# Two-layer sequence model with retention, gated recurrence and expert lookup

A Trainium2 kernel in raw Bass, and a series of changes to it. Each change is traced through the code, then its result is given.

The sync engine streams weight blocks through the four slots of `raw`. The scalar engine copies each block outside the `ada` sections into a high half in `spl`, the vector engine subtracts to get the low half, and the tensor engine forms each product with a tile of such a block from three matmuls into the eight PSUM banks of `ps`. Each `norm` squares `x` into `h` pair by pair on the scalar engine, sums over partitions with matmuls against `ones`, and, except for the last, scales with modulation columns from `mod`, which the conditioning groups fill. The gpsimd engine loads constants and tables, spills and restores `x`, moves states, and stores the final `h` to `t["y"]`. The engines are ordered against each other by semaphores whose counts run through the whole program, so each wait names a total number of earlier increments.

## The inputs

The reference program's inputs, by name, type and shape:

~~~text
x_prompt: float32 [1, 256, 1024]
x_sample: float32 [8, 4, 1024]
state_ret: float32 [1, 8, 4, 128, 128]
state_conv: float32 [1, 8, 2, 512]
state_hgrn: float32 [1, 8, 8, 128, 128]
c_prompt: float32 [1, 1024]
c_sample: float32 [8, 1024]
ada_w: float32 [2, 1024, 6144]
ada_b: float32 [2, 6144]
norm_mix_g: float32 [2, 1024]
norm_ffn_g: float32 [2, 1024]
ab_w_in: float32 [1, 1024, 3584]
ret_norm_g: float32 [1, 4, 128]
conv_w: float32 [1, 3, 512]
ab_w_out: float32 [1, 1024, 1024]
hg_w_in: float32 [1, 1024, 4096]
hg_lower_bounds: float32 [2, 1024]
hg_norm_g: float32 [1, 8, 128]
hg_w_out: float32 [1, 1024, 1024]
peer_wq: float32 [2, 1024, 2048]
peer_keys: float32 [2, 8, 2, 128, 128]
peer_u: float32 [2, 16384, 1024]
peer_v: float32 [2, 16384, 1024]
final_norm_g: float32 [1024]
~~~

## The kernel

This version passes the check below. Parts that the changes do not touch are left out, as marked.

~~~python
from contextlib import ExitStack
import numpy as np
import concourse.bass as bass
from concourse import mybir
F32 = mybir.dt.float32
F32R = mybir.dt.float32r
U32 = mybir.dt.uint32
ALU = mybir.AluOpType
ACT = mybir.ActivationFunctionType
AX = mybir.AxisListType
P = 128
D_MODEL = 1024
KC = D_MODEL // P
T_PROMPT = 256
N_SEQ, L_SEQ = 8, 4
T_SAMPLE = N_SEQ * L_SEQ
T = T_PROMPT + T_SAMPLE
PAST_LEN = 2048
LAYERS = 2
RET_HEADS = 4
HG_HEADS = 8
PEER_HEADS = 8
TOPK = 16
N_KEYS = 128
LISTS = 2 * PEER_HEADS
EPS = 1e-6
LOWEST = -3.0e38
NS = N_SEQ + 2
TILES = [(0, P), (P, P), (T_PROMPT, T_SAMPLE)]
LEVELS = [64, 32, 16, 8, 4, 2, 1]
N_LEV = len(LEVELS)
SCALE = float(P) ** -0.5
PAIRS = KC // 2
RING = 4
HALF = D_MODEL // 2
ADA, AB_IN, OUT, WQ, EXP, HG_IN = 48, 28, 8, 16, 128, 32
ROWS = 512
SECTIONS = [("ada0a", 16), ("ab_in", AB_IN), ("ada0b", 32), ("ab_out", OUT), ("wq0", WQ), ("u0", EXP), ("ada1", ADA),
            ("v0", EXP), ("hg_in", HG_IN), ("hg_out", OUT), ("wq1", WQ), ("u1", EXP), ("v1", EXP)]
COUNT = dict(SECTIONS)
FIRST, SPLIT, LINEAR = {}, {}, {}
# ... lines 42 to 47 left out
FOLLOWED = {"ab_out": "wq0", "wq0": "u0", "v0": "hg_in", "hg_in": "hg_out", "hg_out": "wq1", "wq1": "u1", "u1": "v1"}
TOKENS = 24
LOG_GAMMA = np.log(1.0 - 2.0 ** (-5.0 - np.arange(RET_HEADS)))
# ... lines 51 to 54 left out
    def enter(self, i, per):
        self.base, self.local, self.i, self.per = self.base + self.local, 0, i, per
    def leave(self, times):
        assert self.local == self.per
        self.base, self.local, self.i = self.base + self.per * times, 0, None
    def count(self):
        self.local += 1
    def static(self):
        return self.base + self.local
    def at(self, more=0):
        v = self.base + self.local + more
        return v if self.i is None else self.i * self.per + v
def trunk(nc, t):
    with ExitStack() as ctx:
        def sb(name, shape, dt=F32):
            return ctx.enter_context(nc.sbuf_tensor(name, shape, dt))
        def sem(name):
            return ctx.enter_context(nc.semaphore(name))
# ... lines 73 to 85 left out
        ps = ctx.enter_context(nc.psum_tensor("ps", [P, 8, 512], F32))
# ... lines 87 to 180 left out
        ada_b = sb("ada_b", [P, LAYERS, ADA])
        norm_g = sb("norm_g", [P, 2 * LAYERS, KC])
        amp = sb("amp", [P, KC, NS])
        const_landed = sem("const_landed")
        c_landed, x_landed = sem("c_landed"), sem("x_landed")
        raw_landed = [sem(f"raw_landed{s}") for s in range(RING)]
        high_ready, low_ready, half_done = sem("high_ready"), sem("low_ready"), sem("half_done")
        lin_free = sem("lin_free")
        glue_full, glue_free = sem("glue_full"), sem("glue_free")
        chain = sem("chain")
        c_silu = sem("c_silu")
        ada_full = sem("ada_full")
        ada_row, ada_turned, ada_read = sem("ada_row"), sem("ada_turned"), sem("ada_read")
        x_ready = sem("x_ready")
        sq_ready, var_ready, std_ready = sem("sq_ready"), sem("var_ready"), sem("std_ready")
        h_ready, h_high, h_low = sem("h_ready"), sem("h_high"), sem("h_low")
        ret_tables = sem("ret_tables")
        roped_ready, qd_ready, vmask_ready = sem("roped_ready"), sem("qd_ready"), sem("vmask_ready")
        state_ready, state_stored = sem("state_ready"), sem("state_stored")
        sqo_ready, varo_ready, stdo_ready = sem("sqo_ready"), sem("varo_ready"), sem("stdo_ready")
        mixer_done, keys_landed = sem("mixer_done"), sem("keys_landed")
        x_spilled, x_back = sem("x_spilled"), sem("x_back")
        exped, picks_ready = sem("exped"), sem("picks_ready")
        first_ready, second_ready = sem("first_ready"), sem("second_ready")
        onehot_free = sem("onehot_free")
        apart_ready, apart_squared = sem("apart_ready"), sem("apart_squared")
        gate_free = sem("gate_free")
        gelu_ready, topk_done, choice_ready, w_ready = sem("gelu_ready"), sem("topk_done"), sem("choice_ready"), sem("w_ready")
        w_high, w_low = sem("w_high"), sem("w_low")
        hg_tables, keep_ready, log_ready, bound_in, bound_out = sem("hg_tables"), sem("keep_ready"), sem("log_ready"), sem("bound_in"), sem("bound_out")
        gates_ready, staged, s_updated = sem("gates_ready"), sem("staged"), sem("s_updated")
        s_landed, s_stored = [sem(f"s_landed{j}") for j in range(2)], [sem(f"s_stored{j}") for j in range(2)]
        tok_full, tok_out = sem("tok_full"), sem("tok_out")
        o_full, o_out = sem("o_full"), sem("o_out")
        diff_ready, fac_ready, x_lev_ready = sem("diff_ready"), sem("fac_ready"), sem("x_lev_ready")
        h_s1_ready, h_vm_ready = sem("h_s1_ready"), sem("h_vm_ready")
        y_ready, out_done = sem("y_ready"), sem("out_done")
        x_spill = t["x_spill"]
        block = ctx.enter_context(nc.Block())
        def section(eng, name, step, first=False, groups=None):
            n = COUNT[name] // RING
            lo, hi = groups or (0, n)
            if first:
                for s in range(RING):
                    step(lo, s)
                lo += 1
            end = hi - 1 if hi == n else hi
            if end > lo:
                with eng.Fori(lo, end) as i:
                    for s in range(RING):
                        step(i, s)
            if hi == n:
                for s in range(RING):
                    step(n - 1, s)
        def of_head(head, times, more):
            pair, j = head
            return pair * (2 * times) + (j * times + more)
# ... lines 238 to 243 left out
        def _(sp):
            def load(name, src, before=None, groups_before=0):
                def step(i, s):
                    if isinstance(i, int) and i == 0:
                        if before is not None and before.startswith("ada"):
                            sp.wait_ge(ada_full, 4 * groups_before + s - 3)
                        elif before is not None:
                            sp.wait_ge(low_ready, 2 * (SPLIT[before] + COUNT[before] + s - 3))
                    elif name.startswith("ada"):
                        sp.wait_ge(ada_full, i * 4 + (4 * groups_before + s - 3))
                    else:
                        sp.wait_ge(low_ready, i * 8 + 2 * (SPLIT[name] + s - 3))
                    sp.dma_start(raw[:, s, :], src[i * 4 + s]).then_inc(raw_landed[s], 16)
                section(sp, name, step, first=True)
            load("ada0a", t["ada_w"][0][0:16])
            load("ab_in", t["ab_w_in"], "ada0a", 4)
            load("ada0b", t["ada_w"][0][16:48], "ab_in", 4)
            load("ab_out", t["ab_w_out"], "ada0b", 12)
            load("wq0", t["peer_wq"][0], "ab_out")
            load("u0", t["peer_u"][0], "wq0")
            load("ada1", t["ada_w"][1], "u0", 12)
            load("v0", t["peer_v"][0], "ada1", 24)
            load("hg_in", t["hg_w_in"], "v0")
            load("hg_out", t["hg_w_out"], "hg_in")
            load("wq1", t["peer_wq"][1], "hg_out")
            load("u1", t["peer_u"][1], "wq1")
            load("v1", t["peer_v"][1], "u1")
        @block.gpsimd
        def _(pool):
            pool.dma_start(cs[:], t["c"]).then_inc(c_landed, 16)
            pool.dma_start(x, t["x"]).then_inc(x_landed, 16)
            for dst, src in ((ones[:], t["ones"]), (ident[:], t["ident"]), (iota[:], t["iota"]),
                             (ada_b[:], t["ada_b"]), (norm_g[:], t["norm_g"]), (small[:, 32:64], t["gains"])):
                pool.dma_start(dst, src).then_inc(const_landed, 16)
            for dst, src in ((cos_t, t["cos"]), (sin_t, t["sin"]), (swap, t["swap"]), (q_decay, t["q_decay"]),
                             (att_decay, t["att_decay"]), (att_decay_s[0:T_SAMPLE], t["att_decay_s"]),
# ... lines 280 to 282 left out
            def peer(l):
                pool.wait_ge(mixer_done, l + 1)
                pool.dma_start(keys, t["peer_keys"][l]).then_inc(keys_landed, 16)
                pool.wait_ge(x_ready, 2 * l + 1)
                pool.dma_start(x_spill, x).then_inc(x_spilled, 16)
                pool.wait_ge(choice_ready, l + 1)
                pool.wait_ge(gelu_ready, EXP * (l + 1))
                with pool.Fori(0, T // TOKENS) as i:
                    for g in range(TOKENS // 4):
                        n = i * (TOKENS // 4) + (T // 4 * l + g)
                        pool.wait_ge(second_ready, n + 1)
                        pool.tensor_tensor(apart[:, g % 2], iota[:, None, :].broadcast_to([P, 4, P]),
                                           choice[:, 1, bass.ds(i * TOKENS + 4 * g, 4)][:, :, None].broadcast_to([P, 4, P]),
                                           ALU.subtract).then_inc(apart_ready, 1)
                pool.wait_ge(half_done, 2 * (SPLIT[f"v{l}"] + KC + 1))
                pool.dma_start(x, x_spill).then_inc(x_back, 16)
            pool.wait_ge(state_ready, 1)
# ... lines 300 to 303 left out
            peer(0)
            pool.wait_ge(half_done, 2 * (SPLIT["v0"] + EXP))
            for dst, src in ((restart, t["restart"]), (lev_mask, t["lev_mask"]), (lev_masks[0:T_SAMPLE], t["lev_masks"]),
                             (h_seq_mask[0:T_SAMPLE], t["seq_mask"]), (bounds, t["bounds"])):
# ... lines 308 to 318 left out
                    pool.wait_ge(s_stored[j], pair * 16 + 16)
                    load_state((pair + 1, j), j)
            for j in range(2):
                store_state((HG_HEADS // 2 - 1, j), j)
            for j in range(2):
                pool.wait_ge(s_stored[j], 16 * (HG_HEADS // 2))
            pool.wait_ge(state_ready, 2)
            pool.dma_start(t["hg_p"], h_out).then_inc(state_stored, 16)
            peer(1)
            pool.wait_ge(y_ready, 1)
            pool.dma_start(t["y"], h).then_inc(out_done, 16)
            pool.wait_ge(out_done, 16)
            pool.wait_ge(state_stored, 16 * 5)
            pool.wait_ge(x_spilled, 32)
        @block.scalar
        def _(act):
            def high_half(number, group, slot, part):
                act.wait_ge(raw_landed[slot], (group + 1) * 16)
                if not (isinstance(number, int) and number < 2):
                    act.wait_ge(half_done, number * 2 + (part - 3))
                cols = slice(HALF * part, HALF * part + HALF)
                act.activation(spl[:, slot % 2, 0, cols], raw[:, slot, cols], ACT.Copy).then_inc(high_ready, 1)
            def high(number, group, slot):
                high_half(number, group, slot, 0)
                high_half(number, group, slot, 1)
            def split_high(name, i, s, ahead=1, parts=(0, 1)):
                if (nxt := after(name, i, s, ahead)) is not None:
                    for part in parts:
                        high_half(*nxt, (s + ahead) % 4, part)
            def read_out(name, reader, groups, first=False):
                if groups[0] == 0:
                    split_high(name, 0, 0)
                    split_high(name, 0, 0, ahead=2, parts=(0,))
                def step(i, s):
                    act.wait_ge(half_done, i * 8 + 2 * (SPLIT[name] + s + 1))
                    reader(i, s)
                    split_high(name, i, s, ahead=2, parts=(1,))
# ... lines 356 to 360 left out
            def cond_column(g):
                act.wait_ge(ada_turned, 2 * g + 2)
                for q in range(4):
                    c = 4 * g + q
                    ins = act.activation(mod[:, c, :], ps[:, g % 2, NS * q:NS * q + NS], ACT.Identity, bias=ada_b[:, 0, c:c + 1])
                ins.then_inc(ada_read, 2)
            def conditioning(groups):
                for g in groups:
                    cond_row(g)
                    if g > groups[0]:
                        cond_column(g - 1)
                cond_column(groups[-1])
# ... lines 373 to 375 left out
            def next_column(g, r, chunk):
                act.wait_ge(ada_turned, g * 2 + (r + 1))
                for q in range(2):
                    c = chunk + (2 * r + q)
                    ins = act.activation(mod[:, bass.ds(c, 1), :].rearrange("p a n -> p (a n)"), ps[:, 1, NS * q:NS * q + NS],
                                         ACT.Identity, bias=ada_b[:, 1, bass.ds(c, 1)])
                ins.then_inc(ada_read, 1)
            def copy_out(name, dst, func, groups, first=False):
                def reader(i, s):
                    act.activation(dst[:, bass.ds(i * 4 + s, 1), :], ps[:, s % 2:s % 2 + 1, 0:T], func).then_inc(lin_free, 1)
                read_out(name, reader, groups, first)
            def only_split(name):
                section(act, name, lambda i, s: split_high(name, i, s))
            def norm(j):
                if j == 0:
                    act.wait_ge(x_landed, 16)
                else:
                    act.wait_ge(x_ready, j)
                for c in range(PAIRS):
                    act.activation(h[:, 2 * c:2 * c + 2, :], x[:, 2 * c:2 * c + 2, :], ACT.Square).then_inc(sq_ready, 1)
                act.wait_ge(var_ready, j + 1)
                act.activation(rstd[:], rstd[:], ACT.Sqrt).then_inc(std_ready, 1)
            def high_input(k):
                for c in range(PAIRS):
                    act.wait_ge(h_ready, PAIRS * (k - 1) + c + 1)
                    act.activation(hs[:, 0, 2 * c:2 * c + 2, :], h[:, 2 * c:2 * c + 2, :], ACT.Copy).then_inc(h_high, 1)
            def peer(l):
                norm(2 * l + 1)
                high_input(3 * l + 3)
                act.wait_ge(state_stored, 64 if l == 0 else 80)
                copy_out(f"wq{l}", query, ACT.Copy, (0, WQ // 4))
                act.wait_ge(x_spilled, 16 * (l + 1))
                def expert_in(i, s):
                    act.activation(gates[:, bass.ds(i * 4 + s, 1), :], ps[:, s % 2:s % 2 + 1, 0:T], ACT.Gelu).then_inc(gelu_ready, 1)
                read_out(f"u{l}", expert_in, groups=(0, topk_row // 4))
                act.wait_ge(topk_done, l + 1)
                act.activation(rstd[:], rstd[:], ACT.Exp).then_inc(exped, 1)
                read_out(f"u{l}", expert_in, groups=(topk_row // 4, EXP // 4))
                if l == 0:
                    act.sem_inc(second_ready, 2)
                with act.Fori(0, T // TOKENS) as i:
                    for g in range(TOKENS // 4):
                        n = i * (TOKENS // 4) + (T // 4 * l + g)
                        act.wait_ge(apart_ready, n + 1)
                        act.activation(apart[:, g % 2], apart[:, g % 2].bitcast(F32), ACT.Square).then_inc(apart_squared, 1)
                        act.wait_ge(apart_squared, n + 1)
                        act.wait_ge(onehot_free, i * TOKENS + (T * l + 4 * g + 4))
                        act.activation(seconds[:, g % 2], apart[:, g % 2].bitcast(F32), ACT.Relu, bias=1.0, scale=-1.0).then_inc(second_ready, 1)
                        if l == 0:
                            if g in (2, 4):
                                next_column(i + 12, g // 2 - 1, i * 4)
                            if g in (0, 2):
                                next_row(i + 12, g // 2)
                if l == 0:
                    high(SPLIT["v0"], FIRST["v0"] // 4, 0)
                def weight_high(e, slot):
                    act.activation(hs[:, 0, bass.ds(slot, 1), :], gates[:, bass.ds(e, 1), :], ACT.Copy).then_inc(w_high, 1)
                act.wait_ge(w_ready, (T // 4) * (l + 1))
                weight_high(0, 0)
                def expert_out(i, s):
                    split_high(f"v{l}", i, s)
                    if not (isinstance(i, int) and 4 * i + s == EXP - 1):
                        act.wait_ge(half_done, i * 8 + 2 * (SPLIT[f"v{l}"] + s))
                        weight_high(i * 4 + (s + 1), (s + 1) % 2)
                section(act, f"v{l}", expert_out)
            act.wait_ge(c_landed, 16)
            act.activation(cs[:], cs[:], ACT.Silu).then_inc(c_silu, 1)
            norm(0)
            act.wait_ge(const_landed, 16 * 6)
            conditioning(range(4))
            high(0, FIRST["ab_in"] // 4, 0)
            high_input(1)
            copy_out("ab_in", proj0, ACT.Copy, (0, 3), first=True)
            copy_out("ab_in", proj0, ACT.Silu, (3, 4))
            copy_out("ab_in", proj0, ACT.Copy, (4, 7))
            conditioning(range(4, 9))
            act.wait_ge(sqo_ready, 1)
            act.activation(swapped[:, 0:RET_HEADS, :], h[:, 0:RET_HEADS, :], ACT.Square).then_inc(sqo_ready, 1)
            for hd in range(RET_HEADS):
                act.wait_ge(varo_ready, hd + 1)
                act.activation(roped[:, hd, :], roped[:, hd, :], ACT.Sqrt).then_inc(stdo_ready, 1)
            high_input(2)
            conditioning(range(9, 12))
            high(SPLIT["ab_out"], FIRST["ab_out"] // 4, 0)
            only_split("ab_out")
            peer(0)
            norm(2)
            high_input(4)
            copy_out("hg_in", proj1, ACT.Silu, (0, 2))
            copy_out("hg_in", proj1, ACT.Sigmoid, (2, 4))
            copy_out("hg_in", proj1, ACT.Copy, (4, 6))
            copy_out("hg_in", proj1, ACT.Silu, (6, 8))
            act.wait_ge(bound_in, 1)
# ... lines 469 to 513 left out
        def _(dve):
            chained, taken = Tally(), Tally()
            def link(ins):
                chained.count()
                ins.then_inc(chain, 1)
                dve.wait_ge(chain, chained.at())
            def product():
                bank = 2 + taken.static() % 4
# ... lines 522 to 524 left out
            def released():
                dve.wait_ge(glue_free, taken.at())
            def low(number, slot):
                for part in range(2):
                    dve.wait_ge(high_ready, number * 2 + (part + 1))
                    cols = slice(HALF * part, HALF * part + HALF)
                    dve.tensor_tensor(spl[:, slot % 2, 1, cols], raw[:, slot, cols],
                                      spl[:, slot % 2, 0, cols].bitcast(F32), ALU.subtract).then_inc(low_ready, 1)
            def split_low(name, i, s):
                if (nxt := after(name, i, s)) is not None:
                    low(nxt[0], (s + 1) % 4)
            def only_split(name, first=False, groups=None):
                section(dve, name, lambda i, s: split_low(name, i, s), first=first, groups=groups)
            def mean_root(j):
                s = product()
                dve.tensor_scalar(rstd[:], s[:, 0:T], 1.0 / D_MODEL, None, ALU.mult).then_inc(glue_free, 1)
                released()
                dve.tensor_scalar(rstd[:], rstd[:], EPS, None, ALU.add).then_inc(var_ready, 1)
                dve.wait_ge(std_ready, j + 1)
                link(dve.reciprocal(rstd[:], rstd[:]))
            def norm(j, k):
                part = 24 * (j % 2)
                if j == 0:
                    mean_root(j)
                    dve.wait_ge(ada_read, 2 * 4)
                    low(0, 0)
                gain = norm_g[:, j, :, None].broadcast_to([P, KC, NS])
                link(dve.tensor_scalar(amp[:], mod[:, part + 8:part + 16, :], 1.0, None, ALU.add))
                link(dve.tensor_tensor(amp[:], amp[:], gain, ALU.mult))
                if j > 0:
                    mean_root(j)
                by_seq = h[:, :, T_PROMPT:T].rearrange("p k (s j) -> p k s j", j=L_SEQ)
                for c in range(PAIRS):
                    pair = slice(2 * c, 2 * c + 2)
                    link(dve.tensor_tensor(h[:, pair, :], x[:, pair, :], rstd[:, None, :].broadcast_to([P, 2, T]), ALU.mult))
                    for n in (2 * c, 2 * c + 1):
                        dve.tensor_scalar(h[:, n, 0:T_PROMPT], h[:, n, 0:T_PROMPT], amp[:, n, 0:1], mod[:, part + n, 0:1],
                                          ALU.mult, ALU.add)
                        ins = dve.tensor_tensor(by_seq[:, n], by_seq[:, n], amp[:, n, 1:9, None].broadcast_to([P, N_SEQ, L_SEQ]), ALU.mult)
                    link(ins)
                    for n in (2 * c, 2 * c + 1):
                        ins = dve.tensor_tensor(by_seq[:, n], by_seq[:, n], mod[:, part + n, 1:9, None].broadcast_to([P, N_SEQ, L_SEQ]), ALU.add)
                    ins.then_inc(h_ready, 1)
                    if c > 0:
                        low_input(k, c - 1)
                low_input(k, PAIRS - 1)
            def low_input(k, c):
                dve.wait_ge(h_high, PAIRS * (k - 1) + c + 1)
                pair = slice(2 * c, 2 * c + 2)
                dve.tensor_tensor(hs[:, 1, pair, :], h[:, pair, :], hs[:, 0, pair, :].bitcast(F32), ALU.subtract).then_inc(h_low, 1)
            def add_to_x(k, k_static, bank, gate, freed, freed_value):
                xk = x[:, k, :] if k_static else x[:, bass.ds(k, 1), :]
                xk = xk if k_static else xk.rearrange("p a t -> p (a t)")
                if k_static:
                    gp, gsq = gate[:, k, 0:1], gate[:, k, 1:9]
                else:
                    gp = mod[:, bass.ds(k + gate, 1), 0:1].rearrange("p a t -> p (a t)")
                    gsq = mod[:, bass.ds(k + gate, 1), 1:9].rearrange("p a t -> p (a t)")
                dve.scalar_tensor_tensor(out=xk[:, 0:T_PROMPT], in0=bank[:, 0:T_PROMPT], scalar=gp,
                                         in1=xk[:, 0:T_PROMPT], op0=ALU.mult, op1=ALU.add)
                dve.tensor_tensor(samp_tmp, bank[:, T_PROMPT:T].rearrange("p (s j) -> p s j", j=L_SEQ),
                                  gsq[:, :, None].broadcast_to([P, N_SEQ, L_SEQ]), ALU.mult).then_inc(freed, 1)
                dve.wait_ge(freed, freed_value)
                xs = xk[:, T_PROMPT:T].rearrange("p (s j) -> p s j", j=L_SEQ)
                return dve.tensor_tensor(xs, xs, samp_tmp, ALU.add)
            def project_out(name, gate):
                def step(i, s):
                    split_low(name, i, s)
                    dve.wait_ge(half_done, i * 8 + 2 * (SPLIT[name] + s + 1))
                    ins = add_to_x(i * 4 + s, False, ps[:, s % 2, :], gate, lin_free, i * 4 + (LINEAR[name] + s + 1))
                    link(ins)
                for i in range(OUT // RING):
                    for s in range(RING):
                        step(i, s)
                dve.sem_inc(x_ready, 1)
            def retention():
                dve.wait_ge(ret_tables, 16 * 10)
                dve.wait_ge(lin_free, LINEAR["ab_out"])
                for c in range(2 * RET_HEADS):
                    s = product()
                    dve.tensor_tensor(swapped[:, c, :], s[:, 0:T], sin_t, ALU.mult).then_inc(glue_free, 1)
                link(dve.tensor_tensor(roped, proj0[:, 0:8, :], cos_t[:, None, :].broadcast_to([P, 8, T]), ALU.mult))
                released()
                dve.tensor_tensor(roped, roped, swapped, ALU.add).then_inc(roped_ready, 1)
                dve.wait_ge(roped_ready, 1)
                dve.tensor_tensor(qd, roped[:, 0:4, :], q_decay, ALU.mult).then_inc(qd_ready, 1)
# ... lines 611 to 895 left out
            def turn_picks(l):
                for c in range(2):
                    s = product()
                    dve.tensor_copy(choice[:, :, P * c:P * c + P], s[:, 0:3 * P].rearrange("p (q i) -> p q i", i=P)).then_inc(glue_free, 1)
                dve.wait_ge(picks_ready, l + 1)
                for q in range(3):
                    ins = dve.transpose(choice[:, q, T_PROMPT:T], pick_of[2][:, q, :])
# ... lines 903 to 926 left out
            def peer(l):
                norm(2 * l + 1, 3 * l + 3)
                only_split(f"wq{l}")
                dve.wait_ge(state_stored, 64 if l == 0 else 80)
                dve.tensor_copy(amp[:], mod[:, 40:48, :])
                group = topk(l)
                middle = topk_row // 4 + 1
                only_split(f"u{l}", groups=(group, middle))
                gate_picks(l)
                only_split(f"u{l}", groups=(middle, EXP // 4))
                turn_picks(l)
                dve.wait_ge(gelu_ready, EXP * (l + 1))
                weigh(l)
                if l == 0:
                    low(SPLIT["v0"], 0)
                def weight_low(e, slot):
                    dve.tensor_tensor(hs[:, 1, slot, :], gates[:, bass.ds(e, 1), :].rearrange("p a t -> p (a t)"),
                                      hs[:, 0, slot, :].bitcast(F32), ALU.subtract).then_inc(w_low, 1)
                dve.wait_ge(w_high, EXP * l + 1)
                weight_low(0, 0)
                def expert_out(i, s):
                    split_low(f"v{l}", i, s)
                    if not (isinstance(i, int) and 4 * i + s == EXP - 1):
                        dve.wait_ge(w_high, i * 4 + (EXP * l + s + 2))
                        weight_low(i * 4 + (s + 1), (s + 1) % 2)
                section(dve, f"v{l}", expert_out)
                dve.wait_ge(half_done, 2 * (SPLIT[f"v{l}"] + EXP))
                dve.wait_ge(x_back, 16 * (l + 1))
                for k in range(KC):
                    chained.count()
                    ins = add_to_x(k, True, ps[:, k, :], amp, chain, chained.at())
                    link(ins)
                dve.sem_inc(x_ready, 1)
            norm(0, 1)
            only_split("ab_in", first=True)
            retention()
            head_norm(RET_HEADS, roped[:, 0:RET_HEADS, :], proj0[:, 12:16, :], ret_gain, 0, 2)
            low(SPLIT["ab_out"], 0)
            dve.wait_ge(ada_read, 2 * 12)
            project_out("ab_out", 16)
            peer(0)
            dve.wait_ge(ada_read, 2 * 24)
            norm(2, 4)
            only_split("hg_in")
            hgrn()
            head_norm(HG_HEADS, proj1[:, 8:16, :], proj1[:, 24:32, :], hg_gain, RET_HEADS, 5)
            project_out("hg_out", 16)
            peer(1)
            mean_root(4)
            link(dve.tensor_tensor(h, x, rstd[:, None, :].broadcast_to([P, KC, T]), ALU.mult))
            dve.tensor_tensor(h, h, final_gain[:, :, None].broadcast_to([P, KC, T]), ALU.mult).then_inc(y_ready, 1)
        @block.tensor
        def _(pe):
            made = Tally()
            def bank():
                n = 2 + made.static() % 4
                if made.static() >= 4 or made.i is not None:
                    pe.wait_ge(glue_free, made.at(-3))
                made.count()
                return ps[:, n, :]
            def three(out, slot, cols, high, low, start, stop):
                pe.matmul(out, spl[:, slot, 0, cols], high, start=start, stop=False, skip_group_check=True)
                pe.matmul(out, spl[:, slot, 0, cols], low, start=False, stop=False, skip_group_check=True)
                return pe.matmul(out, spl[:, slot, 1, cols], high, start=False, stop=stop, skip_group_check=True)
            def linear(name, src, first=False, read=lin_free, read_before=None, groups=None, entry=None):
                m0 = LINEAR[name] if read_before is None else read_before
                def step(i, s):
                    if not (isinstance(i, int) and 4 * i + m0 + s < 2):
                        pe.wait_ge(read, i * 4 + (m0 + s - 1))
                    for k in range(KC):
                        if entry and s == 0 and k % 2 == 0:
                            pe.wait_ge(h_low, PAIRS * (entry - 1) + k // 2 + 1)
                        if k % 4 == 0:
                            pe.wait_ge(low_ready, i * 8 + (2 * (SPLIT[name] + s) + k // 4 + 1))
                        ins = three(ps[:, s % 2, 0:T], s % 2, slice(k * P, k * P + P), src[:, 0, k, :], src[:, 1, k, :],
                                    k == 0, k == KC - 1)
                        if k % 4 == 3:
                            ins.then_inc(half_done, 1)
                section(pe, name, step, first=first, groups=groups)
            def condition(out, group):
                for k in range(KC):
# ... lines 1008 to 1011 left out
                    if k % 2:
                        ins.then_inc(ada_full, 1)
            def condition_first(g, start=False):
                if g > 1:
                    pe.wait_ge(ada_row, 2 * (g - 1))
                condition(ps[0:NS, 6 + g % 2, :], (FIRST["ada0a"] // 4 + g) if g < 4 else (FIRST["ada0b"] // 4 + g - 4))
                if not start:
                    turn_first(g - 1)
            def turn_first(g):
                pe.wait_ge(ada_row, 2 * (g + 1))
                if g > 1:
                    pe.wait_ge(ada_read, 2 * (g - 1))
                for q in range(4):
                    ins = pe.matmul(ps[:, g % 2, NS * q:NS * q + NS], cond_rows[g % 2][:, P * q:P * q + P], ident[0:NS, 0:NS], start=True, stop=True)
                ins.then_inc(ada_turned, 2)
            def turn(g, r):
                pe.wait_ge(ada_row, g * 2 + (r + 1))
                pe.wait_ge(ada_read, g * 2 + r)
                for q in range(2):
                    ins = pe.matmul(ps[:, 1, NS * q:NS * q + NS], half_rows[:, P * q:P * q + P], ident[0:NS, 0:NS], start=True, stop=True)
                ins.then_inc(ada_turned, 1)
            def sum_squares(src, j):
                s = bank()
                for k in range(KC):
                    if k % 2 == 0:
                        pe.wait_ge(sq_ready, PAIRS * j + k // 2 + 1)
                    ins = pe.matmul(s[:, 0:T], ones[:], src[:, k, :], start=k == 0, stop=k == KC - 1)
                ins.then_inc(glue_full, 1)
            def head_squares(heads, src, k):
                pe.wait_ge(sqo_ready, k)
                for hd in range(heads):
                    s = bank()
                    pe.matmul(s[:, 0:T], ones[:], src[:, hd, :], start=True, stop=True).then_inc(glue_full, 1)
            def retention():
                pe.wait_ge(ret_tables, 16 * 10)
                pe.wait_ge(lin_free, LINEAR["ab_out"])
                for c in range(2 * RET_HEADS):
                    s = bank()
# ... lines 1050 to 1056 left out
                condition_first(5)
                pe.wait_ge(roped_ready, 1)
                for t0, n in TILES:
                    s = bank()
# ... lines 1061 to 1075 left out
                condition_first(7)
                pe.wait_ge(qd_ready, 1)
                pe.wait_ge(glue_free, made.at(-1))
                for hd in range(RET_HEADS):
# ... lines 1080 to 1086 left out
                        ins = pe.matmul(s[:, lo:lo + L_SEQ], ret_state[:, q, hd, :], qd[:, hd, lo:lo + L_SEQ],
                                        start=False, stop=q == N_SEQ - 1, skip_group_check=True)
                    ins.then_inc(glue_full, 1)
                condition_first(8)
                for hd in range(RET_HEADS):
                    pe.wait_ge(vmask_ready, hd + 1)
                    for g in range(2):
                        s = bank()
                        pe.matmul(s, ktok[0:32, 2, hd, :], ret_vmask[:, 4 * g:4 * g + 4, :], start=True, stop=True).then_inc(glue_full, 1)
                turn_first(8)
            def hgrn():
                def head_products(head, slot):
                    pe.wait_ge(staged, of_head(head, 3, 3))
                    for c, (t0, n) in enumerate(TILES):
                        ins = pe.transpose(ps[0:n, 6, c * P:c * P + P], stage[:, slot, 2, t0:t0 + n], ident[:])
                    ins.then_inc(tok_full, 1)
                    pe.wait_ge(x_lev_ready, of_head(head, 1, 1))
                    for c, (t0, n) in enumerate(TILES):
                        ins = pe.transpose(ps[0:n, 7, c * P:c * P + P], fac[:, slot, 7, t0:t0 + n], ident[:])
# ... lines 1106 to 1124 left out
                    pe.wait_ge(s_landed[slot], head[0] * 16 + 16)
                    pe.wait_ge(h_s1_ready, of_head(head, 1, 1))
                    o = ps[:, 0, :]
                    for c in range(2):
# ... lines 1129 to 1138 left out
                    ins.then_inc(o_full, 1)
                    pe.wait_ge(h_vm_ready, of_head(head, 1, 1))
                    for g in range(2):
                        s = bank()
                        pe.matmul(s, h_ktok[0:32, 2, :], h_vmask[0:32, 4 * g:4 * g + 4, :], start=True, stop=True).then_inc(glue_full, 1)
                    pe.wait_ge(o_out, of_head(head, 1, 1))
                with pe.Fori(0, HG_HEADS // 2) as pair:
                    made.enter(pair, 16)
                    for j in range(2):
                        head_products((pair, j), j)
                made.leave(HG_HEADS // 2)
            def peer(l):
                sum_squares(h, 2 * l + 1)
                linear(f"wq{l}", hs, entry=3 * l + 3)
                pe.wait_ge(lin_free, LINEAR[f"wq{l}"] + WQ)
                pe.wait_ge(keys_landed, 16 * (l + 1))
                for t0, n in TILES[0:2]:
                    for g in range(4):
                        s = bank()
                        for j in range(4 * g, 4 * g + 4):
                            lo = (j - 4 * g) * P
                            ins = pe.matmul(s[:, lo:lo + P], query[:, j, t0:t0 + n], keys[:, j, :], start=True, stop=True)
                        ins.then_inc(glue_full, 1)
                s = bank()
                for j in range(LISTS):
                    g, lo = 32 * (j // 4), (j % 4) * P
                    ins = pe.matmul(s[g:g + 32, lo:lo + P], query[:, j, T_PROMPT:T], keys[:, j, :], start=True, stop=True)
                ins.then_inc(glue_full, 1)
                middle = topk_row // 4 + 3
                linear(f"u{l}", hs, first=l == 0, read=gelu_ready, read_before=EXP * l, groups=(0, middle))
                pe.wait_ge(picks_ready, l + 1)
                for c in range(2):
                    s = bank()
                    for q in range(3):
                        ins = pe.transpose(s[:, q * P:q * P + P], pick_of[c][:, q, :], ident[:])
                    ins.then_inc(glue_full, 1)
                linear(f"u{l}", hs, read=gelu_ready, read_before=EXP * l, groups=(middle, EXP // 4))
                pe.wait_ge(gelu_ready, EXP * (l + 1))
                pe.wait_ge(choice_ready, l + 1)
                if l == 0:
                    pe.sem_inc(onehot_free, 8)
                with pe.Fori(0, T // TOKENS) as i:
                    if l == 0:
                        pe.wait_ge(ada_row, i * 2 + 24)
                        condition(ps[0:NS, 0, :], i + FIRST["ada1"] // 4)
                    for g in range(TOKENS // 4):
                        pe.wait_ge(gate_free, i * (TOKENS // 4) + ((T // 4) * l + g + 1))
                        for j in range(4):
                            pe.wait_ge(first_ready, i * TOKENS + (T * l + 4 * g + j + 1))
                            if j == 0:
                                pe.wait_ge(second_ready, i * (TOKENS // 4) + (T // 4 * l + g + 1 + 2))
                            pe.matmul(ps[:, 6 + g % 2, j * P:j * P + P], onehot[:, (4 * g + j) % 8, :], seconds[:, g % 2, j, :].bitcast(F32),
                                      start=True, stop=True).then_inc(onehot_free, 1)
                        if l == 0 and g in (1, 3):
                            turn(i + 12, g // 2)
                pe.wait_ge(w_ready, (T // 4) * (l + 1))
                pe.wait_ge(glue_free, made.at())
                if l == 0:
                    pe.wait_ge(ada_read, 2 * 24)
                def expert_out(i, s):
                    e = 4 * i + s if isinstance(i, int) else None
                    pe.wait_ge(w_low, i * 4 + (EXP * l + s + 1))
                    for k in range(KC):
                        if k % 4 == 0:
                            pe.wait_ge(low_ready, i * 8 + (2 * (SPLIT[f"v{l}"] + s) + k // 4 + 1))
                        ins = three(ps[:, k, 0:T], s % 2, slice(k * P, k * P + P), hs[:, 0, s % 2, :], hs[:, 1, s % 2, :],
                                    e == 0, e == EXP - 1)
                        if k % 4 == 3:
                            ins.then_inc(half_done, 1)
                section(pe, f"v{l}", expert_out, first=True)
                pe.wait_ge(x_ready, 2 * l + 2)
            pe.wait_ge(c_silu, 1)
            condition_first(0, start=True)
            pe.wait_ge(const_landed, 16 * 6)
            sum_squares(h, 0)
            for g in range(1, 4):
                condition_first(g)
            turn_first(3)
            pe.wait_ge(ada_read, 2 * 4)
            linear("ab_in", hs, first=True, entry=1)
            retention()
            head_squares(RET_HEADS, swapped, 2)
            for g in range(9, 12):
                condition_first(g, start=g == 9)
            turn_first(11)
            pe.wait_ge(ada_read, 2 * 12)
            linear("ab_out", hs, entry=2)
            peer(0)
            sum_squares(h, 2)
            linear("hg_in", hs, entry=4)
            hgrn()
            head_squares(HG_HEADS, logf, 4)
            linear("hg_out", hs, entry=5)
            peer(1)
            sum_squares(h, 4)
def tables():
    f = np.float32
    half = P // 2
    inv = (1.0 / (f(10000.0) ** np.linspace(0.0, 1.0, half, dtype=f))).astype(f)
    step = np.concatenate([np.arange(T_PROMPT), np.tile(np.arange(L_SEQ), N_SEQ) + PAST_LEN]).astype(f)
    ang = (step[:, None] * inv[None, :]).astype(f)
    cos, sin = np.cos(ang).T, np.sin(ang).T
    rows = np.arange(P)
    swap = (rows[:, None] == (rows[None, :] + half) % P).astype(f)
    in_chunk = np.concatenate([np.arange(T_PROMPT) % P, np.tile(np.arange(L_SEQ), N_SEQ)])
# ... lines 1244 to 1265 left out
def kernel(x_prompt, x_sample, state_ret, state_conv, state_hgrn, c_prompt, c_sample,
# ... lines 1267 to 1310 left out
    for name, a in ins.items():
        arrays[f"in_{name}"] = np.ascontiguousarray(a)
        t[name] = nc.dram_tensor(f"in_{name}", a.shape, F32, kind="ExternalInput").ap()
    for name, shape in outs.items():
        t[name] = nc.dram_tensor(f"out_{name}", shape, F32, kind="ExternalOutput").ap()
    t["x_spill"] = nc.dram_tensor("x_spill", (P, KC, T), F32, kind="Internal").ap()
# ... lines 1317 to 1327 left out
~~~

## The check

Each version is built for the chip and then run in the instruction-level simulator with its race detector on. The run must end, and the outputs must be finite and agree with the reference within bounds. A version can fail by a data race (a PSUM bank conflict among them), a semaphore race, a deadlock, NaN or inf, wrong values, a read of memory that it has not written, or a refusal by the build. The simulator fills memory that was never written with NaN and refuses most reads of bytes that still belong to an earlier tile.

## Change 1, to the kernel above

~~~diff
--- before.py
+++ after.py
@@ -1031,10 +1031,9 @@
                     ins = pe.matmul(ps[:, 1, NS * q:NS * q + NS], half_rows[:, P * q:P * q + P], ident[0:NS, 0:NS], start=True, stop=True)
                 ins.then_inc(ada_turned, 1)
             def sum_squares(src, j):
+                pe.wait_ge(sq_ready, j + 1)
                 s = bank()
                 for k in range(KC):
-                    if k % 2 == 0:
-                        pe.wait_ge(sq_ready, PAIRS * j + k // 2 + 1)
                     ins = pe.matmul(s[:, 0:T], ones[:], src[:, k, :], start=k == 0, stop=k == KC - 1)
                 ins.then_inc(glue_full, 1)
             def head_squares(heads, src, k):
@@ -1093,7 +1092,9 @@
                     for g in range(2):
                         s = bank()
                         pe.matmul(s, ktok[0:32, 2, hd, :], ret_vmask[:, 4 * g:4 * g + 4, :], start=True, stop=True).then_inc(glue_full, 1)
-                turn_first(8)
+                for g in range(9, 12):
+                    condition_first(g)
+                turn_first(11)
             def hgrn():
                 def head_products(head, slot):
                     pe.wait_ge(staged, of_head(head, 3, 3))
@@ -1149,7 +1150,8 @@
                 made.leave(HG_HEADS // 2)
             def peer(l):
                 sum_squares(h, 2 * l + 1)
-                linear(f"wq{l}", hs, entry=3 * l + 3)
+                pe.wait_ge(h_low, 3 * l + 3)
+                linear(f"wq{l}", hs)
                 pe.wait_ge(lin_free, LINEAR[f"wq{l}"] + WQ)
                 pe.wait_ge(keys_landed, 16 * (l + 1))
                 for t0, n in TILES[0:2]:
@@ -1207,28 +1209,28 @@
                             ins.then_inc(half_done, 1)
                 section(pe, f"v{l}", expert_out, first=True)
                 pe.wait_ge(x_ready, 2 * l + 2)
+            pe.wait_ge(const_landed, 16 * 7)
             pe.wait_ge(c_silu, 1)
-            condition_first(0, start=True)
-            pe.wait_ge(const_landed, 16 * 6)
-            sum_squares(h, 0)
-            for g in range(1, 4):
-                condition_first(g)
+            for g in range(4):
+                condition_first(g, start=g == 0)
             turn_first(3)
             pe.wait_ge(ada_read, 2 * 4)
-            linear("ab_in", hs, first=True, entry=1)
+            sum_squares(h, 0)
+            pe.wait_ge(h_low, 1)
+            linear("ab_in", hs, first=True)
             retention()
             head_squares(RET_HEADS, swapped, 2)
-            for g in range(9, 12):
-                condition_first(g, start=g == 9)
-            turn_first(11)
+            pe.wait_ge(h_low, 2)
             pe.wait_ge(ada_read, 2 * 12)
-            linear("ab_out", hs, entry=2)
+            linear("ab_out", hs)
             peer(0)
             sum_squares(h, 2)
-            linear("hg_in", hs, entry=4)
+            pe.wait_ge(h_low, 4)
+            linear("hg_in", hs)
             hgrn()
             head_squares(HG_HEADS, logf, 4)
-            linear("hg_out", hs, entry=5)
+            pe.wait_ge(h_low, 5)
+            linear("hg_out", hs)
             peer(1)
             sum_squares(h, 4)
 def tables():
~~~

The change makes the tensor engine wait once per input on sq_ready and h_low, and moves sum_squares(h, 0) and condition_first groups 9 to 11. Two things are to be checked: whether the waits on const_landed and ada_read ahead of sum_squares(h, 0) can pass without depending on its result, and whether the new sq_ready and h_low counts imply that every chunk of h and hs is written.

The gpsimd loop over `ones`, `ident`, `iota`, `ada_b`, `norm_g` and `small` issues six DMAs, each with `.then_inc(const_landed, 16)`, which makes 96. The tensor engine now opens with `pe.wait_ge(const_landed, 16 * 7)`, which is 112. It parks there, before any matmul.

The rest follows. `ada_full` stays 0, so the sync engine fills four slots and waits for 1. The scalar engine's `norm(0)` raises `sq_ready` to 4 and waits for `var_ready` at 1. That comes from `mean_root(0)` on the vector engine, which needs the bank of `sum_squares(h, 0)`, behind the 112. The run deadlocks.

Further faults lie later in the same stream. `pe.wait_ge(ada_read, 2 * 4)` now precedes `sum_squares(h, 0)`, yet `cond_column` raises `ada_read` only after the scalar engine's `norm(0)`, which needs that sum. At the second place, `norm` and `low_input` each add 4 per input, one per pair, so `sq_ready` or `h_low` at 1 covers pair 0 alone. The first wait hides all of these.

Verdict: it deadlocks.

Result: the version deadlocked.

~~~text
DeadlockException: Deadlock detected!
simulate(): machine quiescent with 9 timeline(s) still parked — deadlock:
  The program has branches, so an instruction said to be still to come may never run.
  Core 0: PE is stuck at I-8028 (EventSemaphore, just before kernel.py:1010): const_landed (Sem100) is 96 and must be >= 112. Everything found on this core that adds to it has run; PL I-834 (DMACopy, kernel.py:277) is the last in program order.
  Core 0: DVE is stuck at I-3796 (TensorScalarPtr, kernel.py:540): glue_full (Sem111) is 0 and must be >= 1. PE I-8109 (Matmult, kernel.py:1037) would add 1, but comes 61 instructions after I-8028, where PE is stuck; 85 more instructions would add to it.
[cut]
~~~

## Change 2, to the kernel above

~~~diff
--- before.py
+++ after.py
@@ -448,15 +448,14 @@
             copy_out("ab_in", proj0, ACT.Copy, (0, 3), first=True)
             copy_out("ab_in", proj0, ACT.Silu, (3, 4))
             copy_out("ab_in", proj0, ACT.Copy, (4, 7))
-            conditioning(range(4, 9))
+            conditioning(range(4, 12))
+            high(SPLIT["ab_out"], FIRST["ab_out"] // 4, 0)
             act.wait_ge(sqo_ready, 1)
             act.activation(swapped[:, 0:RET_HEADS, :], h[:, 0:RET_HEADS, :], ACT.Square).then_inc(sqo_ready, 1)
             for hd in range(RET_HEADS):
                 act.wait_ge(varo_ready, hd + 1)
                 act.activation(roped[:, hd, :], roped[:, hd, :], ACT.Sqrt).then_inc(stdo_ready, 1)
             high_input(2)
-            conditioning(range(9, 12))
-            high(SPLIT["ab_out"], FIRST["ab_out"] // 4, 0)
             only_split("ab_out")
             peer(0)
             norm(2)
@@ -543,11 +542,7 @@
                 dve.wait_ge(std_ready, j + 1)
                 link(dve.reciprocal(rstd[:], rstd[:]))
             def norm(j, k):
-                part = 24 * (j % 2)
-                if j == 0:
-                    mean_root(j)
-                    dve.wait_ge(ada_read, 2 * 4)
-                    low(0, 0)
+                l, part = j // 2, 24 * (j % 2)
                 gain = norm_g[:, j, :, None].broadcast_to([P, KC, NS])
                 link(dve.tensor_scalar(amp[:], mod[:, part + 8:part + 16, :], 1.0, None, ALU.add))
                 link(dve.tensor_tensor(amp[:], amp[:], gain, ALU.mult))
~~~

The change runs the scalar engine's conditioning for groups 9 to 11 and the first ab_out split before its sqo_ready wait, and drops the j == 0 block from the vector engine's norm. Two things are to be checked: whether rstd, mod and low(0, 0) are still supplied for norm(0), and whether the tensor engine can serve groups 9 to 11 before the scalar engine's later sqo_ready increment.

`norm(0, 1)` is the vector engine's first call. With the `j == 0` block gone and `if j > 0:` guarding the other `mean_root(j)`, its first instruction is `link(dve.tensor_scalar(amp[:], mod[:, part + 8:part + 16, :], 1.0, None, ALU.add))`. Here `part` is 0, so it reads chunks 8 to 15 of `mod`, with no wait ahead of it.

Those chunks are written by `cond_column` for groups 2 and 3 on the scalar engine, inside `conditioning(range(4))`, which follows its `norm(0)`. That `norm(0)` waits for `var_ready` at 1, which `mean_root` raises, and the vector engine no longer calls it for `j` = 0. The read of `mod` therefore meets memory that was never written. `rstd` and `low(0, 0)` are lost as well, but are needed later.

The second place also fails. `cond_column(9)` waits for `ada_turned` at 20, and `turn_first(8)` leaves it at 18. `turn_first(9)` sits in `condition_first(10)`, behind `head_squares(RET_HEADS, swapped, 2)`, which waits for the scalar engine's postponed Square into `swapped`. That circle lies far beyond the first read.

Verdict: it reads memory that it has not written, or goes out of bounds.

Result: the version read memory that it had not written, or went out of bounds.

~~~text
RuntimeError: Attempt to read data for sbuf tensor mod (id: 10) accessed memory that's uninitialized
~~~

## Change 3, to the kernel above

~~~diff
--- before.py
+++ after.py
@@ -192,6 +192,7 @@
         ada_full = sem("ada_full")
         ada_row, ada_turned, ada_read = sem("ada_row"), sem("ada_turned"), sem("ada_read")
         x_ready = sem("x_ready")
+        x_pair = sem("x_pair")
         sq_ready, var_ready, std_ready = sem("sq_ready"), sem("var_ready"), sem("std_ready")
         h_ready, h_high, h_low = sem("h_ready"), sem("h_high"), sem("h_low")
         ret_tables = sem("ret_tables")
@@ -325,9 +326,11 @@
             pool.wait_ge(state_ready, 2)
             pool.dma_start(t["hg_p"], h_out).then_inc(state_stored, 16)
             peer(1)
-            pool.wait_ge(y_ready, 1)
-            pool.dma_start(t["y"], h).then_inc(out_done, 16)
-            pool.wait_ge(out_done, 16)
+            for half in range(2):
+                chunks = slice(4 * half, 4 * half + 4)
+                pool.wait_ge(y_ready, half + 1)
+                pool.dma_start(t["y"][:, chunks], h[:, chunks]).then_inc(out_done, 16)
+            pool.wait_ge(out_done, 32)
             pool.wait_ge(state_stored, 16 * 5)
             pool.wait_ge(x_spilled, 32)
         @block.scalar
@@ -389,9 +392,11 @@
             def norm(j):
                 if j == 0:
                     act.wait_ge(x_landed, 16)
-                else:
+                elif j % 2:
                     act.wait_ge(x_ready, j)
                 for c in range(PAIRS):
+                    if j in (2, 4):
+                        act.wait_ge(x_pair, PAIRS * (j // 2 - 1) + c + 1)
                     act.activation(h[:, 2 * c:2 * c + 2, :], x[:, 2 * c:2 * c + 2, :], ACT.Square).then_inc(sq_ready, 1)
                 act.wait_ge(var_ready, j + 1)
                 act.activation(rstd[:], rstd[:], ACT.Sqrt).then_inc(std_ready, 1)
@@ -955,7 +960,11 @@
                 for k in range(KC):
                     chained.count()
                     ins = add_to_x(k, True, ps[:, k, :], amp, chain, chained.at())
-                    link(ins)
+                    if k % 2:
+                        ins.then_inc(x_pair, 1)
+                        dve.wait_ge(x_pair, l * PAIRS + k // 2 + 1)
+                    else:
+                        link(ins)
                 dve.sem_inc(x_ready, 1)
             norm(0, 1)
             only_split("ab_in", first=True)
@@ -973,8 +982,11 @@
             project_out("hg_out", 16)
             peer(1)
             mean_root(4)
-            link(dve.tensor_tensor(h, x, rstd[:, None, :].broadcast_to([P, KC, T]), ALU.mult))
-            dve.tensor_tensor(h, h, final_gain[:, :, None].broadcast_to([P, KC, T]), ALU.mult).then_inc(y_ready, 1)
+            for k in range(KC):
+                ins = dve.scalar_tensor_tensor(out=h[:, k, :], in0=x[:, k, :], scalar=final_gain[:, k:k + 1], in1=rstd[:],
+                                               op0=ALU.mult, op1=ALU.mult)
+                if k % 4 == 3:
+                    ins.then_inc(y_ready, 1)
         @block.tensor
         def _(pe):
             made = Tally()
~~~

The change signals x pair by pair through x_pair for norm(2) and norm(4), computes the final h per chunk, and stores it to t["y"] in two halves. Two things are to be checked: whether each x_pair count that norm waits for implies that both chunks of that pair of x are final, and whether each y_ready count implies that the four chunks of h being stored are written.

In `peer(l)` the vector engine adds chunks k = 0 to 7. Even k ends in `link(ins)`, which waits for that add; odd k ends in `ins.then_inc(x_pair, 1)`, so each layer adds 4. `norm(2)` waits for 1 to 4 and `norm(4)` for 5 to 8, matching layers 0 and 1. At each count the even chunk was already waited for and the odd chunk's last add has completed. Its prompt columns were written two operations earlier, with a wait on `chain` between. All adds follow the waits on `half_done` and `x_back`. The tensor engine still waits for `x_ready` at `2 * l + 2`, so its sum touches no bank still being added.

The final loop writes `h[:, k, :]` eight times and raises `y_ready` after k = 3 and k = 7. The Trainium skill's PSUM page states that VectorE's queue is strict FIFO and that engine-attached updates fire on completion. Count 1 thus covers chunks 0 to 3, as one `h_ready` count in the unchanged `norm` covers the two chunks of a pair, and count 2 covers 4 to 7, exactly the slices stored. Two DMAs bring `out_done` to 32.

Verdict: it passes the check.

Result: the version passed the check.
